# A change to a kernel

A Trainium2 kernel in raw Bass. Each change is traced through the code before it is run; then its result is given, and at the end why.

## The inputs

From the reference program:

~~~python
D_MODEL = 1024
BATCH = 1
SEQ = 1024
DEPTH = 1
N_HEADS = 8
QK_NOPE_DIM = 64
QK_ROPE_DIM = 32
QK_DIM = QK_NOPE_DIM + QK_ROPE_DIM
V_DIM = 64
Q_LORA = 256
KV_LORA = 256
ROPE_THETA = 10000.0
Q_BLOCK = 128
F_GROUPS = 4
F_GROUP_DIM = 128
F_DIM = F_GROUPS * F_GROUP_DIM
N_BRANCH = 2
IN_DIM = Q_LORA + KV_LORA + QK_ROPE_DIM + F_DIM + N_BRANCH * D_MODEL
SPLITS = (Q_LORA, Q_LORA + KV_LORA, Q_LORA + KV_LORA + QK_ROPE_DIM, Q_LORA + KV_LORA + QK_ROPE_DIM + F_DIM)
PEER_HEADS = 8
PEER_NKEYS = 128
PEER_EXPERTS = PEER_NKEYS * PEER_NKEYS
PEER_QDIM = 256
PEER_HALF = PEER_QDIM // 2
PEER_TOPK = 16
PEER_CHUNK = 128
DN_ALPHA = (2.0 * DEPTH) ** 0.25
DN_BETA = (8.0 * DEPTH) ** -0.25
LN_EPS = 1e-5
RMS_EPS = 1e-6
kernel_name = "hybrid_mla_fnet_peer_deepnorm_encoder"
_drawn_inputs = setup_inputs
def setup_inputs(seed: int = 0) -> dict:
    key = jax.random.key(seed)
    ks = jax.random.split(key, 24)
    f32 = jnp.float32
    def nrm(k, shape, scale):
        return jax.random.normal(k, shape, f32) * scale
    L = DEPTH
    return {
        'x': nrm(ks[0], (BATCH, SEQ, D_MODEL), 1.0),
        'ln0_g': 1.0 + nrm(ks[1], (D_MODEL,), 0.02),
        'ln0_b': nrm(ks[2], (D_MODEL,), 0.02),
        'w_in': nrm(ks[3], (L, D_MODEL, IN_DIM), D_MODEL ** -0.5),
        'b_in': nrm(ks[4], (L, IN_DIM), 0.02),
        'q_norm_g': 1.0 + nrm(ks[5], (L, Q_LORA), 0.02),
        'kv_norm_g': 1.0 + nrm(ks[6], (L, KV_LORA), 0.02),
        'w_uq': nrm(ks[7], (L, Q_LORA, N_HEADS * QK_DIM), Q_LORA ** -0.5),
        'w_uk': nrm(ks[8], (L, KV_LORA, N_HEADS * QK_NOPE_DIM), KV_LORA ** -0.5),
        'w_uv': nrm(ks[9], (L, KV_LORA, N_HEADS * V_DIM), DN_BETA * KV_LORA ** -0.5),
        'w_o_attn': nrm(ks[10], (L, N_HEADS * V_DIM, D_MODEL), (N_HEADS * V_DIM) ** -0.5),
        'w_fourier': nrm(ks[11], (L, F_DIM, D_MODEL), DN_BETA * F_DIM ** -0.5),
        'w_out': nrm(ks[12], (L, D_MODEL, D_MODEL), DN_BETA * D_MODEL ** -0.5),
        'b_out': nrm(ks[13], (L, D_MODEL), 0.02),
        'ln1_g': 1.0 + nrm(ks[14], (L, D_MODEL), 0.02),
        'ln1_b': nrm(ks[15], (L, D_MODEL), 0.02),
        'peer_w_q': nrm(ks[16], (L, D_MODEL, PEER_HEADS * PEER_QDIM), D_MODEL ** -0.5),
        'peer_keys': nrm(ks[17], (L, PEER_HEADS, 2, PEER_NKEYS, PEER_HALF), PEER_HALF ** -0.5),
        'peer_w_u': nrm(ks[18], (L, PEER_EXPERTS, D_MODEL), D_MODEL ** -0.5),
        'peer_w_v': nrm(ks[19], (L, PEER_EXPERTS, D_MODEL), DN_BETA),
        'ln2_g': 1.0 + nrm(ks[20], (L, D_MODEL), 0.02),
        'ln2_b': nrm(ks[21], (L, D_MODEL), 0.02),
    }
def setup_inputs(seed=0):
    import zlib
    import numpy as np
    out = dict(_drawn_inputs(seed))
    spreads = {}
    factors = {'b_in': 3.416, 'q_norm_g': 8.0, 'kv_norm_g': 8.0, 'ln2_g': 2.958, 'ln2_b': 2.748}
    for name, (base, spread) in spreads.items():
        noise = np.random.default_rng([zlib.crc32(name.encode()), seed]).standard_normal(out[name].shape)
        drawn = base * np.exp(spread * noise) if base else spread * noise
        out[name] = __import__('jax').numpy.asarray(drawn.astype(out[name].dtype))
    for name, factor in factors.items():
        out[name] = (out[name] * factor).astype(out[name].dtype)
    return out
~~~

## The kernel

This version passes the check below. Parts that the changes do not touch are left out, as marked.

~~~python
import math
from contextlib import ExitStack
import concourse.bass as bass
import numpy as np
from concourse import mybir
D = 1024
S = 1024
H, NOPE, ROPE, VD = 8, 64, 32, 64
QK = NOPE + ROPE
LORA = 256
FG, FD = 4, 128
PH, NK, HALF, TOPK = 8, 128, 128, 16
P = 128
ALPHA = 2.0 ** 0.25
LN_EPS, RMS_EPS = 1e-5, 1e-6
KD = D // P
TT = S // P
TILES = 2
GROUP = TILES * P
GROUPS = S // GROUP
SLOTS = PH * TOPK
# ... lines 22 to 34 stand in the diff
A0, A_PERIOD = 0, 5
M0, M_PERIOD = 85, 6
O0 = 133
# ... lines 38 to 43 left out
HAND1 = SLOTS - AHEAD - LEAD
HAND0 = STEPS - AHEAD - LEAD
assert T0 + T_PERIOD + IDS + 3 < HAND0 and T_PERIOD <= PSLOTS // 2 and T0 + PH * T_PERIOD <= STEPS
# ... lines 47 to 53 stand in the diff
    with ctx:
        def sb(name, shape, dt=fp32):
            return ctx.enter_context(nc.sbuf_tensor(name, shape, dt))
        def sem(name):
            return ctx.enter_context(nc.semaphore(name))
        hres_d = nc.dram_tensor("hres_spill", [S, D], fp32).ap()
        hT_d = nc.dram_tensor("hT_spill", [P, KD, S], fp32).ap()
        cqT_d = nc.dram_tensor("cqT_spill", [P, 2, S], fp32).ap()
        yT_d = nc.dram_tensor("yT_spill", [P, FG, S], fp32).ap()
        KT = sb("KT", [P, H, S])
        V = sb("V", [P, TT, H * VD])
        rows = sb("rows", [P, NU + NV, D])
        u_rows, v_rows = rows[:, 0:NU, :], rows[:, NU:NU + NV, :]
        wring = sb("wring", [P, NW, D])
        S2 = sb("S2", [P, TILES, 2 * PH, NK])
        hh = sb("hh", [P, 2 * TILES, D])
        h1_front, h1_peer = hh[:, 0:TILES, :], hh[:, TILES:2 * TILES, :]
        hT_g = sb("hT_g", [P, KD, GROUP])
        av = sb("av", [P, NAV, D])
        ln = sb("ln", [P, 4, D])
        keysT = sb("keysT", [P, 2 * PH, NK])
        yo = sb("yo", [P, 2, D])
        yT_g = yo[:, 0, :].rearrange("p (g t) -> p g t", g=FG)
        oT = yo[:, 1, :].rearrange("p (c t) -> p c t", c=4)
        cqT_g = sb("cqT_g", [P, 2, GROUP])
        o_sb = sb("o_sb", [P, H * VD])
        ybuf = sb("ybuf", [P, D])
# ... lines 81 to 85 left out
        bg = sb("bg", [P, 2, KD])
# ... lines 87 to 94 left out
        iota16 = sb("iota16", [P, TOPK])
# ... lines 96 to 98 left out
        dots = sb("dots", [P, 2, BATCH])
        act_out = sb("act_out", [P, 2, BATCH])
        coef = sb("coef", [P, 2, BATCH])
# ... lines 102 to 109 stand in the diff
        rq = small[:, 21:25]
        gqk = small[:, 25:29].rearrange("p (a b) -> p a b", b=2)
        bz = small[:, 29:33]
        bkr = small[:, 33:34]
        s2_flat = S2[:, :, :, :].rearrange("p t c n -> p t (c n)")
        probs, probsT = s2_flat[:, 0, 0:S], s2_flat[:, 0, S:2 * S]
        mT = s2_flat[:, 0, :].rearrange("p (c t) -> p c t", c=KD)
# ... lines 117 to 127 stand in the diff
        w_uv_sb = ln[:, 1, :].rearrange("p (k n) -> p k n", k=2)
        ln0 = KT[:, 0:3, :]
        h_t = KT[:, 3:5, :]
# ... lines 131 to 134 left out
        cqT_all = V[:, 4:8, :].rearrange("p a b -> p (a b)").rearrange("p (c t) -> p c t", c=2)
        ckvT_all = keysT[:, :, :].rearrange("p a b -> p (a b)").rearrange("p (c t) -> p c t", c=2)
        rope_all = yo[:, 0, :]
# ... lines 138 to 144 stand in the diff
        fA, fB = ps("fA", 1024), ps("fB", 1024)
        mB = ps("mB", 1024)
# ... lines 147 to 166 stand in the diff
        q_in, hT_in, yT_in, hres_in = (sem(n) for n in ("q_in", "hT_in", "yT_in", "hres_in"))
        w_in_s = [sem(f"w_landed{i}") for i in range(NW)]
        w_free = sem("w_free")
        q_ps, q_nope, q_rope, scores_ps, row_max, probs_sb, probsT_ps, probsT_sb, pv_ps = (
            sem(n) for n in ("q_ps", "q_nope", "q_rope", "scores_ps", "row_max", "probs_sb", "probsT_ps",
                             "probsT_sb", "pv_ps"))
        o_done, oT_ps, oT_sb = (sem(n) for n in ("o_done", "oT_ps", "oT_sb"))
        gates_sb, m_done = sem("gates_sb"), sem("m_done")
        var1, std1, h1_done, h1T_ps, h1T_sb = (
            sem(n) for n in ("var1", "std1", "h1_done", "h1T_ps", "h1T_sb"))
        qc_sb, s_ps, s_sb = (sem(n) for n in ("qc_sb", "s_ps", "s_sb"))
        gmax_done, gexp_done = sem("gmax_done"), sem("gexp_done")
        handed, h1_handed = sem("handed"), sem("h1_handed")
        u_in = [sem(f"u_landed{i}") for i in range(NU)]
        v_in = [sem(f"v_landed{i}") for i in range(NV)]
        u_free, scaled, y_read = sem("u_free"), sem("scaled"), sem("y_read")
        act_done, coef_done = sem("act_done"), sem("coef_done")
        av_free, yT_sb, y_ps = (sem(n) for n in ("av_free", "yT_sb", "y_ps"))
        var2, std2, out_ready, stored = (sem(n) for n in ("var2", "std2", "out_ready", "stored"))
        block = ctx.enter_context(nc.Block())
        def tok(t):
            return slice(t * P, (t + 1) * P)
# ... lines 189 to 201 left out
        def _(sp):
            def load(dst, src, s):
                sp.dma_start(dst, src).then_inc(s, 16)
            load(ident[:, :], ident_in, consts_in)
            load(x_t[:, 0, :], x[tok(0), :], x_in[0])
            for j in range(3):
                load(ln0[:, j, :], lnp[j:j + 1, :].to_broadcast([P, D]), ln0_in)
            load(blat, b_lat[0:1, :].to_broadcast([P, 512]), ln0_in)
# ... lines 210 to 222 stand in the diff
            sp.wait_ge(h0_done, TT)
            load(keys_sb, peer_keys.rearrange("c n d -> n c d"), keys_in)
            def stream(g):
                for c in range(CHUNKS):
                    sp.wait_ge(w_free, g * CHUNKS + c + 1)
                    n = 512 if c < WM0 else D
                    load(wring[:, c % NW, 0:n], wstream[c, :, 0:n], w_in_s[c % NW])
            sp.wait_ge(z_ps, 2 * FG)
            for g in range(GROUPS):
                stream(g)
        @block.gpsimd
        def _(pool):
            pool.wait_ge(ln0_in, 64)
            for i in range(TT):
# ... lines 237 to 241 left out
                nc.gpsimd.tensor_tensor(hres_t[:, i % 2, :], hres_t[:, i % 2, :], ln0[:, 2, :], ALU.add).then_inc(hres_sum, 1)
# ... lines 243 to 245 left out
            def gather_u(g, i):
# ... lines 247 to 251 left out
                pool.indirect_dma_start(
                    u_rows[:, ring(g, i, NU), :], None, peer_u,
                    bass.IndirectOffsetOnAxis(ap=ids_peer[:, t, s:s + 1], axis=0)).then_inc(u_in[ring(g, i, NU)], 16)
            def gather_v(g, i):
# ... lines 256 to 258 left out
                pool.indirect_dma_start(
                    v_rows[:, ring(g, i, NV), :], None, peer_v,
                    bass.IndirectOffsetOnAxis(ap=ids_peer[:, t, s:s + 1], axis=0)).then_inc(v_in[ring(g, i, NV)], 16)
# ... lines 262 to 272 left out
        def _(pe):
            mm = nc.tensor.matmul
# ... lines 275 to 279 left out
            for i in range(TT + 1):
# ... lines 281 to 295 left out
                if i < TT:
# ... lines 297 to 301 left out
                    for k in range(KD):
                        last = mm(m0[:, :], hT_all[:, k, tok(i)], w_lat_sb[:, k, :], start=k == 0, stop=k == KD - 1)
                    last.then_inc(lat_ps, 1)
            pe.wait_ge(w_z_in, 32)
            for n in range(2 * FG):
                g, half = divmod(n, 2)
                if positive(n - 3):
                    pe.wait_ge(z_sb, n - 3)
                for k in range(KD):
                    last = mm(banks[n % 4], w_z_sb[:, k, g * FD:(g + 1) * FD], hT_all[:, k, half * 512:(half + 1) * 512],
# ... lines 312 to 316 left out
            for half in range(2):
                for k in range(KD):
# ... lines 319 to 333 stand in the diff
                pair, half = divmod(n, 2)
                if positive(n - 1):
                    pe.wait_ge(k_sb, n - 1)
                for k in range(2):
                    last = mm((m0, m1)[n % 2][:, :], w_uk_sb[:, k, tok(pair)], ckvT_all[:, k, half * 512:(half + 1) * 512],
# ... lines 339 to 341 left out
            for i in range(TT):
                if positive(i - 1):
                    pe.wait_ge(v_sb, i - 1)
                for k in range(2):
                    last = mm((m0, m1)[i % 2][:, :], ckvT_all[:, k, tok(i)], w_uv_sb[:, k, :], start=k == 0, stop=k == 1)
# ... lines 347 to 349 left out
            for b in range(4):
                if positive(b - 1):
                    pe.wait_ge(keys_sbuf, b - 1)
                for j in range(4):
# ... lines 354 to 366 stand in the diff
            def front(g, m):
                for u in range(TILES * H):
                    a = A0 + A_PERIOD * u
                    qt, h = divmod(u, H)
                    if m == a and qt == 0:
# ... lines 372 to 385 left out
                        for k in range(2):
                            last = mm(m0[:, 0:GROUP], wring[:, (c0 + k) % NW, o:o + P], cqT_g[:, k, :],
# ... lines 388 to 432 left out
                for dc in range(KD):
                    a = M0 + M_PERIOD * dc
                    gb, yb = banks[dc % 2], banks[2 + dc % 2]
                    for j in range(2):
                        if m == a + 2 * j:
                            if dc == 0 and j == 0:
                                pe.wait_ge(hT_in, 16 + 16 * (g + 1))
# ... lines 440 to 470 left out
                for t in range(TILES):
                    if m == L0 + 4 + 4 * t:
                        pe.wait_ge(h1_done, g * TILES + t + 1)
                        for k in range(KD):
                            last = tr((fA, fB)[t][:, tok(k)], h1_front[:, t, tok(k)])
                        last.then_inc(h1T_ps, 1)
                for qc in range(2 * PH):
                    a = K0 + K_PERIOD * qc
                    if m == a:
# ... lines 480 to 487 left out
                        for k in range(KD):
                            last = mm(m0[:, (qc % 2) * GROUP:(qc % 2 + 1) * GROUP], w[:, tok(k)], hT_g[:, k, :],
                                      start=k == 0, stop=k == KD - 1)
                        last.then_inc(w_free, 1)
                    if m == a + 3:
# ... lines 493 to 495 left out
                        for t in range(TILES):
                            last = mm(m1[:, (qc % 2) * GROUP + t * P:(qc % 2) * GROUP + (t + 1) * P],
# ... lines 498 to 512 stand in the diff
                if i % SLOTS == 0 and positive(g * TILES + i // SLOTS):
                    pe.wait_ge(yT_sb, g * TILES + i // SLOTS)
                pe.wait_ge(scaled, NV + g * STEPS + i + 1)
                for k in range(KD):
                    last = mm(acc[:, tok(k)], av[:, i % NAV, tok(k)], ident[:, :], is_transpose=True,
                              start=i % SLOTS == 0 and k % 4 == 0, stop=i % SLOTS == SLOTS - 1, skip_group_check=True)
                last.then_inc(av_free, 1)
            def turn_back(g, t):
                pe.wait_ge(yT_sb, g * TILES + t + 1)
                pe.wait_ge((oT_sb, h1T_sb)[t], min(g + 2, GROUPS) * TILES)
                if positive(g * TILES + t):
                    pe.wait_ge(y_read, g * TILES + t)
                for k in range(KD):
                    last = mm(turned_to[t][:, tok(k)], ybuf[:, tok(k)], ident[:, :], is_transpose=True,
                              start=k % 4 == 0, stop=True, skip_group_check=True)
                last.then_inc(y_ps, 1)
            for m in range(STEPS):
                if has_slot(-1, m + LEAD, False):
                    peer(-1, m + LEAD)
                front(0, m)
                dft(m)
            for g in range(GROUPS):
                for m in range(STEPS):
# ... lines 536 to 545 stand in the diff
            def stats(n, src, var_ready):
                for half in range(2):
                    v.bn_stats(st[:, n, 6 * half:6 * half + 6], src[:, half * 512:(half + 1) * 512])
# ... lines 549 to 551 left out
                v.tensor_scalar(sd[:, n, 0:1], mv[:, n, 1:2], LN_EPS, None, ALU.add).then_inc(var_ready, 1)
            def normalise(n, dst, src, std_ready, count, gamma, beta, done):
                v.scalar_tensor_tensor(out=dst, in0=src, scalar=mv[:, n, 0:1], in1=gamma, op0=ALU.subtract, op1=ALU.mult)
                dve.wait_ge(std_ready, count)
                v.reciprocal(sd[:, n, 0:1], sd[:, n, 1:2])
                dve.drain()
                last = v.scalar_tensor_tensor(out=dst, in0=dst, scalar=sd[:, n, 0:1], in1=beta, op0=ALU.mult, op1=ALU.add)
# ... lines 559 to 563 left out
            def latents(i):
# ... lines 565 to 568 left out
                v.tensor_tensor(c, m0[:, :], blat, ALU.add).then_inc(lat_ms, 1)
                dve.drain()
                for j in range(2):
                    v.tensor_tensor_reduce(out=ybuf[:, j * LORA:(j + 1) * LORA], in0=c[:, j * LORA:(j + 1) * LORA],
                                           in1=c[:, j * LORA:(j + 1) * LORA], scale=1.0, scalar=0.0,
                                           op0=ALU.mult, op1=ALU.add, accum_out=rq[:, j:j + 1])
                dve.drain()
                v.tensor_scalar(rq[:, 0:2], rq[:, 0:2], 1.0 / LORA, RMS_EPS, ALU.mult, ALU.add).then_inc(lat_rms, 1)
# ... lines 577 to 585 left out
            for i in range(TT):
# ... lines 587 to 590 left out
                dve.drain()
                if i + 1 < TT:
                    stats0(i + 1)
# ... lines 594 to 599 stand in the diff
                dve.wait_ge(hres_out[i], 16 * (TT // 2))
            dve.wait_ge(h0T_ps, TT)
            for half in range(2):
                cols = slice(half * 512, (half + 1) * 512)
                dve.wait_ge(kr_ps, half + 1)
                bank = (m0, m1)[half]
                v.scalar_tensor_tensor(out=rope_tmp[64:96, 0:512], in0=bank[64:96, :], scalar=bkr[64:96, 0:1],
                                       in1=rope_all[64:96, cols], op0=ALU.add, op1=ALU.mult)
                v.scalar_tensor_tensor(out=ybuf[64:96, 0:512], in0=bank[96:128, :], scalar=bkr[96:128, 0:1],
                                       in1=rope_all[96:128, cols], op0=ALU.add, op1=ALU.mult)
                dve.drain()
# ... lines 611 to 623 stand in the diff
                v.tensor_copy(V[:, i, :], (m0, m1)[i % 2][:, :]).then_inc(v_sb, 1)
            for b in range(4):
# ... lines 626 to 634 stand in the diff
                v.max_index(idx16[:, 0:8], val16[:, 0:8], vals)
                dve.drain()
                v.match_replace(vals, val16[:, 0:8], vals, NEG)
# ... lines 638 to 641 left out
            def front(g, m):
                for u in range(TILES * H):
                    a = A0 + A_PERIOD * u
                    qt, h = divmod(u, H)
                    if m == a + 1 and qt == 0:
# ... lines 647 to 649 left out
                        v.tensor_tensor(prod[64:96, 0, :], m0[64:96, 0:GROUP], rope_g[64:96, :], ALU.mult)
                        v.tensor_tensor(prod[64:96, 1, :], m0[96:128, 0:GROUP], rope_g[96:128, :], ALU.mult)
                        dve.drain()
                        v.tensor_tensor(qT_g[64:96, h, :], prod[64:96, 0, :], prod[64:96, 1, :],
                                        ALU.add).then_inc(q_rope, 1)
# ... lines 655 to 676 left out
                for dc in range(KD):
                    if m == M0 + M_PERIOD * dc + 5:
# ... lines 679 to 683 left out
                        v.tensor_tensor(mT[:, dc, :], prod[:, 0, :], prod[:, 1, :], ALU.add).then_inc(m_done, 1)
# ... lines 685 to 697 left out
            def retrieve(g, t, m, t0, period):
# ... lines 699 to 713 left out
                for q in range(PAIRS):
                    a = t0 + period * (2 * q + 1) + IDS
                    heads, part = slice(2 * q, 2 * q + 2), slice(q * PSLOTS, (q + 1) * PSLOTS)
                    gates = gate_front[:, t, part].rearrange("p (h k) -> p h k", h=2)
                    if m == a:
# ... lines 719 to 721 left out
                        v.tensor_tensor(gates, cv[:, t, heads, :], cv[:, t, heads, 0:1].to_broadcast([P, 2, TOPK]),
                                        ALU.subtract).then_inc(gmax_done, 1)
# ... lines 724 to 740 left out
                    if m == a + 3:
                        dve.drain()
                        v.scalar_tensor_tensor(out=ids_peer[:, t, part], in0=cab[:, 0, :], scalar=float(NK),
                                               in1=cab[:, 1, :], op0=ALU.mult, op1=ALU.add).then_inc(handed, 1)
# ... lines 745 to 754 left out
            def dot(g, m, i):
# ... lines 756 to 769 left out
                v.tensor_tensor_reduce(out=row, in0=row, in1=h1, scale=1.0, scalar=0.0, op0=ALU.mult,
                                       op1=ALU.add, accum_out=dots[:, b, i % BATCH:i % BATCH + 1]).then_inc(u_free, 1)
            def coefs(g, k):
# ... lines 773 to 777 left out
                t, s0 = divmod(k * BATCH, SLOTS)
                v.tensor_tensor(coef[:, k % 2, :], act_out[:, k % 2, :], gate_peer[:, t, s0:s0 + BATCH],
                                ALU.mult).then_inc(coef_done, 1)
            def finish(g, t):
                dve.wait_ge(y_ps, g * TILES + t + 1)
                v.scalar_tensor_tensor(out=ybuf[:, :], in0=h1_peer[:, t, :], scalar=ALPHA, in1=turned_to[t][:, :],
                                       op0=ALU.mult, op1=ALU.add).then_inc(y_read, 1)
                dve.drain()
                stats(2, ybuf, var2)
            def finish_norm(g, t):
                normalise(2, ybuf[:, :], ybuf[:, :], std2, g * TILES + t + 1, ln[:, 2, :], ln[:, 3, :], out_ready)
                dve.drain()
            def peer(g, m, last):
                if has_slot(g, m + LEAD + AHEAD, last):
                    dot(g, m, m + LEAD + AHEAD)
# ... lines 793 to 810 stand in the diff
                    dve.wait_ge(ln_in, 64)
                peer(-1, m, False)
                front(0, m)
                dft(m)
            def group(g, last):
                for m in range(STEPS):
# ... lines 817 to 823 left out
                    if not last:
                        front(g + 1, m)
            for g in range(GROUPS - 1):
                group(g, False)
            group(GROUPS - 1, True)
        @block.scalar
        def _(act):
# ... lines 831 to 834 left out
            def load_queries(g):
                act.dma_start(cqT_g[:, :, :], cqT_d[:, :, bass.ds(g * GROUP, GROUP)]).then_inc(q_in, 16)
                act.dma_start(rope_g[64:128, :], rope_tab[:, bass.ds(g * GROUP, GROUP)]).then_inc(q_in, 16)
# ... lines 838 to 846 left out
            for i in range(TT + 1):
# ... lines 848 to 852 left out
                if i < TT:
                    act.wait_ge(h0T_ps, i + 1)
                    s.activation(hT_all[:, :, tok(i)], fA[:, :].rearrange("p (k t) -> p k t", k=KD),
                                 ACT.Copy).then_inc(h0T_sb, 1)
# ... lines 857 to 860 left out
                if i < TT:
                    act.wait_ge(hres_sum, i + 1)
                    act.dma_start(hres_d[tok(i), :], hres_t[:, i % 2, :]).then_inc(hres_out[i % 2], 16)
            act.drain()
            act.dma_start(hT_d, hT_all[:, :, :]).then_inc(hT_in, 16)
            act.dma_start(cqT_d, cqT_all).then_inc(stored, 16)
            for n in range(2 * FG):
                g, half = divmod(n, 2)
                act.wait_ge(z_ps, n + 1)
                s.activation(zT[:, g, half * 512:(half + 1) * 512], banks[n % 4], ACT.Identity,
# ... lines 871 to 880 stand in the diff
                act.wait_ge(k_ps, n + 1)
                for odd in range(2):
                    last = s.activation(KT[0:NOPE, 2 * pair + odd, half * 512:(half + 1) * 512],
                                        (m0, m1)[n % 2][odd * NOPE:(odd + 1) * NOPE, :], ACT.Copy)
                last.then_inc(k_sb, 1)
            for i in range(2):
                act.wait_ge(hres_out[i], 16 * (TT // 2))
# ... lines 888 to 896 stand in the diff
                    load_queries(g)
                for u in range(TILES * H):
                    a = A0 + A_PERIOD * u
                    qt, h = divmod(u, H)
                    if m == a + 1 and qt == 0:
                        act.wait_ge(q_ps, g * H + h + 1)
                        s.activation(qT_g[0:NOPE, h, :], m0[0:NOPE, 0:GROUP], ACT.Copy).then_inc(q_nope, 1)
# ... lines 904 to 909 left out
                    if h == H - 1 and m == a + 12:
                        act.wait_ge(oT_ps, g * TILES + qt + 1)
                        s.activation(oT[:, :, tok(qt)], m0[:, :].rearrange("p (c t) -> p c t", c=4),
                                     ACT.Copy).then_inc(oT_sb, 1)
                if m == A0 + A_PERIOD * (TILES * H - 1) + 3:
                    act.wait_ge(scores_ps, (g + 1) * TILES * H)
                    act.dma_start(hT_g[:, :, :], hT_d[:, :, bass.ds(g * GROUP, GROUP)]).then_inc(hT_in, 16)
# ... lines 917 to 932 left out
                for t in range(TILES):
# ... lines 934 to 936 left out
                    if m == L0 + 4 * t + 6:
                        act.wait_ge(h1T_ps, g * TILES + t + 1)
                        s.activation(hT_g[:, :, tok(t)], (fA, fB)[t][:, :].rearrange("p (k t) -> p k t", k=KD),
                                     ACT.Copy).then_inc(h1T_sb, 1)
                for qc in range(2 * PH):
                    a = K0 + K_PERIOD * qc
                    if m == a + 1:
# ... lines 944 to 946 left out
                        s.activation(qcT[:, qc % 2, :], m0[:, (qc % 2) * GROUP:(qc % 2 + 1) * GROUP],
                                     ACT.Copy).then_inc(qc_sb, 1)
                    if m == a + 4:
                        act.wait_ge(s_ps, g * 2 * PH + qc + 1)
                        s.activation(S2[:, :, qc, :],
                                     m1[:, (qc % 2) * GROUP:(qc % 2 + 1) * GROUP].rearrange("p (t n) -> p t n", t=TILES),
                                     ACT.Copy).then_inc(s_sb, 1)
                gate_exp(g, 0, m, T0, T_PERIOD)
            def gate_exp(g, t, m, t0, period):
                for q in range(PAIRS):
                    part = slice(q * PSLOTS, (q + 1) * PSLOTS)
                    if m == t0 + period * (2 * q + 1) + IDS + 1:
                        act.wait_ge(gmax_done, (g * TILES + t) * PAIRS + q + 1)
                        s.activation(gate_front[:, t, part], gate_front[:, t, part], ACT.Exp).then_inc(gexp_done, 1)
# ... lines 961 to 965 left out
            def scale(g, i):
# ... lines 967 to 972 left out
                s.activation(av[:, i % NAV, :], v_rows[:, ring(g, i, NV), :], ACT.Copy,
                             scale=coef[:, b, i % BATCH:i % BATCH + 1]).then_inc(scaled, 1)
            def evict(g, t):
                act.wait_ge(stored, 16 * (g * TILES + t) + 16)
                act.wait_ge(av_free, NAV + g * STEPS + (t + 1) * SLOTS)
                s.activation(ybuf[:, :], acc[:, :], ACT.Copy).then_inc(yT_sb, 1)
            def finish(g, t):
                act.wait_ge(var2, g * TILES + t + 1)
                s.activation(sd[:, 2, 1:2], sd[:, 2, 0:1], ACT.Sqrt).then_inc(std2, 1)
            def store(g, t):
# ... lines 983 to 998 stand in the diff
                        act.wait_ge(y_spilled[i], 16 * (FG // 2))
            def gelus(g, m, last):
                if m % BATCH == 2 and has_slot(g, m + LEAD + BATCH, last):
                    gelu(g, (m + LEAD) // BATCH + 1)
            for m in range(STEPS):
# ... lines 1004 to 1006 left out
                front(0, m)
                dft(m)
            def group(g, last):
                for m in range(STEPS):
# ... lines 1011 to 1017 left out
                    if not last:
                        front(g + 1, m)
# ... lines 1020 to 1028 left out
def kernel(**inputs):
# ... lines 1030 to 1036 left out
    swap = np.r_[ROPE // 2:ROPE, 0:ROPE // 2]
# ... lines 1038 to 1040 left out
    uq = np.concatenate([uq, uq[..., NOPE + swap]], axis=-1)
    chunks = []
    for half in range(2):
        for k in range(2):
            c = uq[k, :, 4 * half:4 * half + 4].reshape(P, 512)
            chunks.append(np.concatenate([c, c], axis=1))
    wo, wf = blocks(f["w_o_attn"][0]), blocks(f["w_fourier"][0])
    gw = blocks(w_in[:, g0:])
    for dc in range(KD):
        cols = slice(dc * P, (dc + 1) * P)
        for j in range(2):
            chunks.append(gw[:, :, j * D + dc * P:j * D + (dc + 1) * P].reshape(P, D))
        chunks.append(np.concatenate([wo[:, :, cols], wf[:, :, cols]], axis=1).reshape(P, D))
# ... lines 1054 to 1056 left out
        chunks.append(wq[:, :, qc * P:(qc + 1) * P].reshape(P, D))
    pos = np.arange(S, dtype=np.float32)
    inv = (1.0 / (np.float32(10000.0) ** (np.arange(0, ROPE, 2, dtype=np.float32) / ROPE))).astype(np.float32)
# ... lines 1060 to 1068 stand in the diff
    arrays = {
        "x": f["x"][0],
        "lnp": np.stack([f["ln0_g"], f["ln0_b"], f["b_out"][0], f["ln1_g"][0], f["ln1_b"][0],
# ... lines 1072 to 1074 left out
        "w_kr": blocks(np.concatenate([w_kr, w_kr[:, swap]], axis=1)),
        "b_lat": b_in[None, :kr0],
        "b_zT": b_in[z0:g0].reshape(FG, FD).T,
        "b_krT": np.concatenate([b_kr, b_kr[swap]])[:, None],
        "gqkv": np.stack([f["q_norm_g"][0].reshape(2, P), f["kv_norm_g"][0].reshape(2, P)]).transpose(2, 0, 1),
        "w_uk": blocks(f["w_uk"][0]),
        "w_uv": blocks(f["w_uv"][0]),
        "b_gate": b_in[g0:].reshape(2, KD, P).transpose(2, 0, 1),
        "wstream": np.stack(chunks),
        "peer_keys": f["peer_keys"][0].reshape(2 * PH, NK, HALF),
# ... lines 1085 to 1095 stand in the diff
    for name, a in arrays.items():
        a = np.ascontiguousarray(a)
        feeds[f"in_{name}"] = a
        args.append(nc.dram_tensor(f"in_{name}", a.shape, mybir.dt.from_np(a.dtype), kind="ExternalInput").ap())
    args.append(nc.dram_tensor("out_h", (S, D), mybir.dt.float32, kind="ExternalOutput").ap())
    layer_program(nc, *args)
    r = run_bass_kernel_spmd(nc, [feeds], core_ids=[0])
    return r.results[0]["out_h"].reshape(1, S, D)
~~~

## The check

Each version is built for the chip and then run in the instruction-level simulator with its race detector on. The run must end, and the outputs must be finite and agree with the reference within bounds. A version can fail by a data race, a semaphore race, a deadlock, NaN or inf, wrong values, a read of memory that it has not written, or a refusal by the build. The simulator fills memory that was never written with NaN and refuses most reads of bytes that still belong to an earlier tile.

## Change 1, to the kernel above

~~~diff
--- before.py
+++ after.py
@@ -22,13 +22,14 @@
 STEPS = TILES * SLOTS
 BATCH = 8
 AHEAD = 16
+DFT_PERIOD = 8
 LEAD = 40
 PAIRS = PH // 2
 PSLOTS = SLOTS // PAIRS
 NU = NV = 6
 NAV = 2
 NW = 4
-NDFT = 4
+EVEN, HALFK = S // 4 + 1, S // 4
 WQ0, WM0, WO0, WP0 = 0, 4, 4 + 3 * KD, 4 + 4 * KD
 CHUNKS = WP0 + 2 * PH
 NEG = -3.0e38
@@ -47,7 +48,7 @@
 assert R0 + R_PERIOD + IDS + 3 < HAND1 and R_PERIOD <= PSLOTS // 2 and R0 + PH * R_PERIOD < K0
 assert LEAD % BATCH == 0
 def layer_program(nc, x, lnp, w_lat, w_z, w_kr, b_lat, b_zT, b_krT, gqkv, w_uk, w_uv, b_gate, wstream,
-                  peer_keys, peer_u, peer_v, ident_in, dft_seq, dft_ch, rope_tab, iota_in, altern_in, out):
+                  peer_keys, peer_u, peer_v, ident_in, dft_mat, dft_ch, rope_tab, iota_in, mid_sign, out):
     fp32, i32, u32 = mybir.dt.float32, mybir.dt.int32, mybir.dt.uint32
     ALU, ACT, AX = mybir.AluOpType, mybir.ActivationFunctionType, mybir.AxisListType.X
     ctx = ExitStack()
@@ -102,8 +103,6 @@
         st = sb("st", [P, 3, 12])
         small = sb("small", [P, 34])
         nmax = small[:, 0:2]
-        altern = small[:, 2:3]
-        ymid = small[:, 3:7]
         gsum = small[:, 7:9]
         mv = small[:, 9:15].rearrange("p (a b) -> p a b", b=2)
         sd = small[:, 15:21].rearrange("p (a b) -> p a b", b=2)
@@ -117,11 +116,14 @@
         qT_g = hT_g
         onehot = sb("onehot", [P, PSLOTS, TOPK])
         hT_all = rows[:, 0:KD, :]
-        zcs = hT_all.rearrange("p t (g c) -> p t g c", g=FG)
+        zcs = rows[:, KD:KD + 4, :].rearrange("p a (b n) -> p (a b) n", b=2)
         zT = hh
+        fold = S2[:, :, :, :].rearrange("p t c n -> p (t c n)").rearrange("p (g n) -> p g n", g=FG)
+        zx = hh.rearrange("p g (x n) -> p g x n", x=4)
         w_lat_sb = S2[:, :, :, :].rearrange("p t c n -> p (t c n)").rearrange("p (k n) -> p k n", k=KD)
         w_z_sb = wring[:, :, :].rearrange("p a b -> p (a b)").rearrange("p (k n) -> p k n", k=KD)
-        dft_ring = ln[:, :, :].rearrange("p r (m n) -> p r m n", m=2)
+        dft_sb = ln[:, 2:4, :]
+        mid_sgn, mid_row = yo[0:1, 0, 0:EVEN], yo[0:1, 0, 512:1024]
         w_kr_sb = av[:, 0, 0:512].rearrange("p (k n) -> p k n", k=KD)
         dftc = av[:, 1, 0:2 * FD]
         w_uk_sb = ln[:, 0, :].rearrange("p (k n) -> p k n", k=2)
@@ -138,7 +140,6 @@
         keys_sb = hT_g[:, :, :].rearrange("p a b -> p (a b)").rearrange("p (c d) -> p c d", c=2 * PH)
         y_part = h1_peer
         rope_tmp = prod[:, :, :].rearrange("p a b -> p (a b)")
-        zsum = rope_tmp.rearrange("p (g c) -> p g c", g=FG)
         def ps(name, n):
             return ctx.enter_context(nc.psum_tensor(name, [P, n], fp32))
         acc = ps("acc", D)
@@ -147,20 +148,20 @@
         m0, m1 = mB[:, 0:512], mB[:, 512:1024]
         turned_to = (mB, fA)
         banks = (fA[:, 0:512], fA[:, 512:1024], fB[:, 0:512], fB[:, 512:1024])
-        cos_part, sin_part = acc[:, 0:512], acc[:, 512:1024]
+        cos_even, cos_odd = acc[:, 0:EVEN], acc[:, 512:512 + HALFK]
+        sin_both = acc[:, :].rearrange("p (b n) -> p b n", b=2)[:, :, HALFK:512]
         consts_in, ln0_in = sem("consts_in"), sem("ln0_in")
         x_in = [sem(f"x_in{i}") for i in range(2)]
         w_lat_in, w_z_in, w_kv_in, rope_in, keys_in, ln_in = (
             sem(n) for n in ("w_lat_in", "w_z_in", "w_kv_in", "rope_in", "keys_in", "ln_in"))
-        dft_in = [sem(f"dft_in{i}") for i in range(NDFT)]
+        dft_in, folded = sem("dft_in"), sem("folded")
         var0, std0, h0_done, hres_made, hres_sum, h0T_ps, h0T_sb = (sem(n) for n in ("var0", "std0", "h0_done", "hres_made", "hres_sum", "h0T_ps", "h0T_sb"))
         hres_out = [sem(f"hres_out{i}") for i in range(2)]
         lat_ps, lat_ms, lat_rms, lat_done, latT_ps, latT_sb = (
             sem(n) for n in ("lat_ps", "lat_ms", "lat_rms", "lat_done", "latT_ps", "latT_sb"))
         z_ps, z_sb, kr_ps, kr_sb, kr_all = (sem(n) for n in ("z_ps", "z_sb", "kr_ps", "kr_sb", "kr_all"))
         k_ps, k_sb, v_ps, v_sb = (sem(n) for n in ("k_ps", "k_sb", "v_ps", "v_sb"))
-        zc_ps, dft_used, y_mid, y_done = (sem(n) for n in ("zc_ps", "dft_used", "y_mid", "y_done"))
-        z_sum = sem("z_sum")
+        zc_ps, dft_used, sin_sb, y_done = (sem(n) for n in ("zc_ps", "dft_used", "sin_sb", "y_done"))
         zc_sb = [sem(f"zc_sb{i}") for i in range(2)]
         y_spilled = [sem(f"y_spilled{i}") for i in range(2)]
         keys_ps, keys_sbuf = sem("keys_ps"), sem("keys_sbuf")
@@ -210,13 +211,14 @@
             load(w_lat_sb, w_lat, w_lat_in)
             load(x_t[:, 1, :], x[tok(1), :], x_in[1])
             for dst, src in ((gqk[:, :, :], gqkv), (bz[:, :], b_zT), (bkr[64:128, :], b_krT),
-                             (bg[:, :, :], b_gate), (iota16[:, :], iota_in), (dftc, dft_ch), (altern[:, :], altern_in)):
+                             (bg[:, :, :], b_gate), (iota16[:, :], iota_in), (dftc, dft_ch), (mid_sgn, mid_sign)):
                 load(dst, src, consts_in)
             load(w_z_sb, w_z, w_z_in)
             load(w_kr_sb, w_kr, w_z_in)
             load(w_uk_sb, w_uk, w_kv_in)
             load(w_uv_sb, w_uv, w_kv_in)
             load(rope_all[64:128, :], rope_tab, rope_in)
+            load(dft_sb, dft_mat.rearrange("(h p) n -> p h n", p=P), dft_in)
             for i in range(2, TT):
                 sp.wait_ge(h0_done, i - 1)
                 load(x_t[:, i % 2, :], x[tok(i), :], x_in[i % 2])
@@ -319,15 +321,22 @@
                     last = mm((m0, m1)[half][64:128, :], w_kr_sb[:, k, :], hT_all[:, k, half * 512:(half + 1) * 512],
                               start=k == 0, stop=k == KD - 1)
                 last.then_inc(kr_ps, 1)
-            for n in range(TT * FG):
-                tt, g = divmod(n, FG)
-                if n == 0:
-                    pe.wait_ge(hT_in, 16)
-                if g == 0 or n == 0:
-                    pe.wait_ge(z_sb, 2 * FG)
+            for n in range(2 * FG):
+                g, pair = divmod(n, 2)
+                pe.wait_ge(folded, g + 1)
                 if positive(n - 3):
-                    pe.wait_ge(zc_sb[n % 2], n // 2 - 1)
-                mm(banks[n % 4][:, 0:2 * FD], zT[:, g, tok(tt)], dftc, start=True, stop=True).then_inc(zc_ps, 1)
+                    pe.wait_ge(zc_sb[n % 2], (n - 4) // 2 + 1)
+                for x in range(2):
+                    for half in range(2):
+                        o = (2 * x + half) * FD
+                        last = mm(banks[n % 4][:, o:o + FD], zx[:, g, 2 * pair + x, tok(half)],
+                                  dftc[:, pair * FD:(pair + 1) * FD], start=True, stop=True)
+                last.then_inc(zc_ps, 1)
+            pe.wait_ge(zc_sb[0], 3)
+            for g in range(FG):
+                last = mm(banks[0][0:1, g * FD:(g + 1) * FD], fold[:, g, HALFK:HALFK + 1], dftc[:, 0:FD],
+                          start=True, stop=True)
+            last.then_inc(zc_ps, 1)
             pe.wait_ge(w_kv_in, 32)
             pe.wait_ge(kr_sb, 2)
             for n in range(H):
@@ -354,13 +363,9 @@
                     last = tr((m0, m1)[b % 2][:, tok(j)], keys_sb[:, 4 * b + j, :])
                 last.then_inc(keys_ps, 1)
             pe.wait_ge(keys_sbuf, 4)
-            for e in range(2):
-                pe.wait_ge(zc_sb[e], TT * FG // 2)
-            pe.wait_ge(z_sum, 1)
-            for g in range(FG):
-                last = mm(m0[:, g:g + 1], zsum[:, g, :], altern[:, 0:1], start=True, stop=True)
-            last.then_inc(y_mid, 1)
-            pe.wait_ge(y_mid, 2)
+            pe.wait_ge(zc_sb[0], FG + 1)
+            pe.wait_ge(zc_sb[1], FG)
+            pe.wait_ge(dft_in, 16)
             def chunk(g, c):
                 pe.wait_ge(w_in_s[c % NW], g * (16 * CHUNKS // NW) + 16 * (c // NW + 1))
                 return wring[:, c % NW, :]
@@ -498,15 +503,18 @@
                                       qcT[:, qc % 2, tok(t)], keysT[:, qc, :], start=True, stop=True)
                         last.then_inc(s_ps, 1)
             def dft(m):
-                if m % 2 == 1 and m < 2 * TT * FG:
-                    n = m // 2
-                    g, tt = divmod(n, TT)
-                    if tt == 0 and g > 0:
+                g, step = divmod(m, DFT_PERIOD)
+                if g < FG and step == 1:
+                    if g > 0:
                         pe.wait_ge(y_done, g)
-                    pe.wait_ge(dft_in[n % NDFT], 16 * (n // NDFT + 1))
-                    for cs, part in enumerate((cos_part, sin_part)):
-                        last = mm(part, zcs[:, tt, g, cs * FD:(cs + 1) * FD], dft_ring[:, n % NDFT, cs, :],
-                                  start=tt == 0, stop=tt == TT - 1)
+                    for x, (first, count) in enumerate(((0, EVEN), (512, HALFK), (EVEN, HALFK - 1), (512 + HALFK, HALFK))):
+                        cols = slice(first, first + count)
+                        for half in range(2):
+                            o = (2 * (x % 2) + half) * FD
+                            last = mm(acc[:, cols], zcs[:, 2 * g + x // 2, o:o + FD], dft_sb[:, half, cols],
+                                      start=half == 0, stop=half == 1 and x > 0)
+                        if x == 0:
+                            mm(acc[:, cols], mid_row[:, g * FD:(g + 1) * FD], mid_sgn, start=False, stop=True)
                     last.then_inc(dft_used, 1)
             def peer(g, i):
                 g, i = slot_of(g, i)
@@ -536,10 +544,10 @@
                     for t in range(TILES):
                         if m + LEAD == (t + 1) * SLOTS + 1:
                             turn_back(g, t)
+                    if g + 1 < GROUPS:
+                        front(g + 1, m)
                     if has_slot(g, m + LEAD, g + 1 == GROUPS):
                         peer(g, m + LEAD)
-                    if g + 1 < GROUPS:
-                        front(g + 1, m)
         @block.vector
         def _(dve):
             v = nc.vector
@@ -594,6 +602,20 @@
                 if i >= 1:
                     latents(i - 1)
             latents(TT - 1)
+            for g in range(FG):
+                dve.wait_ge(z_sb, 2 * g + 2)
+                z, a, b = zT[:, g, :], fold[:, g, 0:S // 2 + 1], fold[:, g, S // 2:S]
+                v.tensor_copy(a[:, 0:S // 2 + 1:S // 2], z[:, 0:S // 2 + 1:S // 2])
+                v.tensor_tensor(a[:, 1:S // 2], z[:, 1:S // 2], z[:, S - 1:S // 2:-1], ALU.add)
+                v.tensor_tensor(b[:, 1:S // 2], z[:, 1:S // 2], z[:, S - 1:S // 2:-1], ALU.subtract)
+                dve.drain()
+                v.tensor_tensor(zx[:, g, 0, :], a[:, 0:HALFK], a[:, S // 2:HALFK:-1], ALU.add)
+                v.tensor_tensor(zx[:, g, 1, :], a[:, 0:HALFK], a[:, S // 2:HALFK:-1], ALU.subtract)
+                v.tensor_tensor(zx[:, g, 2, 0:1], b[:, HALFK:HALFK + 1], b[:, HALFK:HALFK + 1], ALU.subtract)
+                v.tensor_tensor(zx[:, g, 2, 1:HALFK], b[:, 1:HALFK], b[:, S // 2 - 1:HALFK:-1], ALU.subtract)
+                v.tensor_copy(zx[:, g, 3, 0:1], b[:, HALFK:HALFK + 1])
+                v.tensor_tensor(zx[:, g, 3, 1:HALFK], b[:, 1:HALFK], b[:, S // 2 - 1:HALFK:-1],
+                                ALU.add).then_inc(folded, 1)
             dve.wait_ge(rope_in, 16)
             dve.wait_ge(consts_in, 16 * 8)
             for i in range(2):
@@ -611,13 +633,11 @@
                 v.tensor_tensor(KT[64:96, 0, cols], rope_tmp[64:96, 0:512], ybuf[64:96, 0:512],
                                 ALU.add).then_inc(kr_sb, 1)
                 dve.drain()
-            for n in range(0, TT * FG, 2):
-                tt, g = divmod(n, FG)
+            for n in range(0, 2 * FG, 2):
                 dve.wait_ge(zc_ps, n + 1)
-                v.tensor_copy(zcs[:, tt, g, :], banks[n % 4][:, 0:2 * FD]).then_inc(zc_sb[0], 1)
-            dve.wait_ge(zc_sb[0], TT * FG // 2)
-            dve.wait_ge(zc_sb[1], TT * FG // 2)
-            v.reduce_sum(zsum, zcs[:, :, :, 0:FD].rearrange("p t g c -> p g c t"), AX).then_inc(z_sum, 1)
+                v.tensor_copy(zcs[:, n, :], banks[n % 4]).then_inc(zc_sb[0], 1)
+            dve.wait_ge(zc_ps, 2 * FG + 1)
+            v.tensor_copy(mid_row, banks[0][0:1, :]).then_inc(zc_sb[0], 1)
             dve.wait_ge(stored, 16)
             for i in range(TT):
                 dve.wait_ge(v_ps, i + 1)
@@ -626,9 +646,6 @@
                 dve.wait_ge(keys_ps, b + 1)
                 v.tensor_copy(keysT[:, 4 * b:4 * b + 4, :].rearrange("p a b -> p (a b)"),
                               (m0, m1)[b % 2][:, :]).then_inc(keys_sbuf, 1)
-            dve.wait_ge(y_mid, 1)
-            v.tensor_copy(ymid[:, :], m0[:, 0:FG]).then_inc(y_mid, 1)
-            dve.drain()
             def topk(vals, val16, idx16):
                 v.max(val16[:, 0:8], vals)
                 dve.drain()
@@ -793,18 +810,19 @@
                 if m % BATCH == 5 and has_slot(g, m + LEAD + BATCH, last):
                     coefs(g, (m + LEAD) // BATCH + 1)
             def dft(m):
-                if m % (2 * TT) == 2 * TT - 1 and m < 2 * TT * FG:
-                    g = m // (2 * TT)
-                    dve.wait_ge(dft_used, TT * (g + 1))
+                g, step = divmod(m, DFT_PERIOD)
+                if g < FG and step == 3:
+                    dve.wait_ge(sin_sb, g + 1)
                     if g >= 2:
                         dve.wait_ge(y_spilled[g % 2], 16)
                     y = y_part[:, g % 2, :]
-                    v.tensor_copy(y[:, S // 2:S // 2 + 1], ymid[:, g:g + 1])
-                    v.tensor_copy(ybuf[:, 0:512], sin_part)
-                    dve.drain()
-                    v.tensor_tensor(y[:, 0:512], cos_part, ybuf[:, 0:512], ALU.add)
-                    v.tensor_tensor(y[:, S - 1:S // 2:-1], cos_part[:, 1:512], ybuf[:, 1:512],
-                                    ALU.subtract).then_inc(y_done, 1)
+                    even, odd = cos_even[:, 1:HALFK], cos_odd
+                    sin_even, sin_odd = ybuf[:, 1:HALFK], ybuf[:, HALFK:2 * HALFK]
+                    v.tensor_copy(y[:, 0:S // 2 + 1:S // 2], cos_even[:, 0:EVEN:HALFK])
+                    v.tensor_tensor(y[:, 2:S // 2:2], even, sin_even, ALU.add)
+                    v.tensor_tensor(y[:, S - 2:S // 2:-2], even, sin_even, ALU.subtract)
+                    v.tensor_tensor(y[:, 1:S // 2:2], odd, sin_odd, ALU.add)
+                    v.tensor_tensor(y[:, S - 1:S // 2:-2], odd, sin_odd, ALU.subtract).then_inc(y_done, 1)
                     dve.drain()
             for m in range(STEPS):
                 if m == L0:
@@ -871,10 +889,9 @@
                              bias=bz[:, g:g + 1]).then_inc(z_sb, 1)
             act.wait_ge(stored, 16)
             load_queries(0)
-            for n in range(1, TT * FG, 2):
-                tt, g = divmod(n, FG)
+            for n in range(1, 2 * FG, 2):
                 act.wait_ge(zc_ps, n + 1)
-                s.activation(zcs[:, tt, g, :], banks[n % 4][:, 0:2 * FD], ACT.Copy).then_inc(zc_sb[1], 1)
+                s.activation(zcs[:, n, :], banks[n % 4], ACT.Copy).then_inc(zc_sb[1], 1)
             act.wait_ge(kr_sb, 2)
             for n in range(H):
                 pair, half = divmod(n, 2)
@@ -888,9 +905,6 @@
             act.wait_ge(hT_in, 16)
             act.wait_ge(kr_all, H - 1)
             act.wait_ge(v_ps, TT)
-            for n in range(NDFT):
-                act.dma_start(dft_ring[:, n, :, :],
-                              dft_seq[:, tok(n), :].rearrange("m p n -> p m n")).then_inc(dft_in[n], 16)
             def front(g, m):
                 if m == 0 and positive(g):
                     act.wait_ge(handed, (g * TILES - 1) * PAIRS)
@@ -983,16 +997,15 @@
                 act.wait_ge(out_ready, g * TILES + t + 1)
                 act.dma_start(out[bass.ds(g * GROUP + t * P, P), :], ybuf[:, :]).then_inc(stored, 16)
             def dft(m):
-                n = m // 2 - 1 + NDFT
-                if m % 2 == 0 and NDFT <= n < TT * FG:
-                    act.wait_ge(dft_used, n - NDFT + 1)
-                    act.dma_start(dft_ring[:, n % NDFT, :, :],
-                                  dft_seq[:, tok(n % TT), :].rearrange("m p n -> p m n")).then_inc(dft_in[n % NDFT], 16)
-                if m % (2 * TT) == 1 and 0 < m // (2 * TT) <= FG:
-                    g = m // (2 * TT) - 1
+                g, step = divmod(m, DFT_PERIOD)
+                if g < FG and step == 2:
+                    act.wait_ge(dft_used, g + 1)
+                    s.activation(ybuf[:, 0:2 * HALFK].rearrange("p (b n) -> p b n", b=2), sin_both,
+                                 ACT.Copy).then_inc(sin_sb, 1)
+                if g < FG and step == 4:
                     act.wait_ge(y_done, g + 1)
                     act.dma_start(yT_d[:, g, :], y_part[:, g % 2, :]).then_inc(y_spilled[g % 2], 16)
-                if m == 2 * TT * FG + 2:
+                if m == DFT_PERIOD * FG:
                     for j in range(4):
                         act.dma_start(ln[:, j, :], lnp[3 + j:4 + j, :].to_broadcast([P, D])).then_inc(ln_in, 16)
                     for i in range(2):
@@ -1060,9 +1073,14 @@
     ang = (pos[None, :] * inv[:, None]).astype(np.float32)
     cos, sin = np.cos(ang), np.sin(ang)
     rope = np.concatenate([cos, cos, -sin, sin]).astype(np.float32)
-    n = np.arange(S)
-    w = 2 * math.pi * ((n[:, None] * n[None, :]) % S) / S
-    dft_seq = np.stack([np.cos(w), np.sin(w)])[:, :, :S // 2].astype(np.float32)
+    n = np.arange(S // 4)
+    even, odd = np.arange(0, S // 2 + 1, 2), np.arange(1, S // 2, 2)
+    def turn(rows, cols):
+        return 2 * math.pi * ((rows[:, None] * cols[None, :]) % S) / S
+    sin_rows = np.r_[S // 4, 1:S // 4]
+    dft_mat = np.concatenate([np.cos(turn(n, even)), np.sin(turn(n, even[1:-1])), np.cos(turn(n, odd)),
+                              np.sin(turn(sin_rows, odd))], axis=1).astype(np.float32)
+    mid_sign = np.cos(turn(np.array([S // 4]), even)).astype(np.float32)
     c = np.arange(FD)
     w = 2 * math.pi * ((c[:, None] * c[None, :]) % FD) / FD
     dft_ch = (np.concatenate([np.cos(w), -np.sin(w)], axis=1) / math.sqrt(S * FD)).astype(np.float32)
@@ -1085,11 +1103,11 @@
         "peer_u": f["peer_w_u"][0],
         "peer_v": f["peer_w_v"][0],
         "ident_in": np.eye(P, dtype=np.float32),
-        "dft_seq": dft_seq,
+        "dft_mat": dft_mat,
         "dft_ch": dft_ch,
         "rope_tab": rope,
         "iota_in": np.tile(np.arange(TOPK, dtype=np.float32), (P, 1)),
-        "altern_in": (1.0 - 2.0 * (np.arange(P) % 2)).astype(np.float32)[:, None],
+        "mid_sign": mid_sign,
     }
     nc = bacc.Bacc("TRN2", target_bir_lowering=False, num_devices=1, dynamic_dma_scratch_size=4096)
     args, feeds = [], {}
~~~

### Trace

1. Hunks in order.
- Constants: NDFT is dropped; DFT_PERIOD=8, EVEN=257 and HALFK=256 are added.
- Parameters: dft_mat and mid_sign replace dft_seq and altern_in.
- Views: zcs moves to rows 8..11 as [P,8,512]. fold is laid on S2, zx on hh (as zT is), dft_sb on ln rows 2..3, and mid_sgn/mid_row on partition 0 of yo. zsum goes.
- PSUM views: cos_even, cos_odd and sin_both on acc.
- Semaphores: a single dft_in, plus folded and sin_sb; y_mid and z_sum go.
- SP: loads mid_sgn and dft_sb.
- PE: new channel loop over `2 * FG`, a mid row, no y_mid block, a new dft, and front before peer in the group loop.
- DVE: fold loop, new zcs copies, new dft.
- ACT: new zcs copies, the dft ring load removed, sin copy, ln load at m=32.
- Host: new tables.

2. Is the folding arithmetic right? a[n]=z[n]+z[1024-n] for n=1..511, with a[0]=z[0] and a[512]=z[512]. b is fold 512..1023 and writes only 513..1023, so a[512] survives. For even k the cosine is symmetric under n→512-n, giving a[0:256] + a[512..257], 256 elements each; a[256] is left over with weight cos(πk/2), which is `mid_sign`. For odd k the difference is used and a[256] has weight 0. For the sine, even k takes b[n]-b[512-n] with row 0 zero. Odd k takes the sum, with b[256] in row 0 and `sin_rows[0]` = 256. The identities hold.

3. Do the table columns match? 257+255+256+256 = 1024. The dft tuples start at 0, 512, 257 and 768, in the host order cos even, cos odd, sin even, sin odd: `(EVEN, HALFK - 1)` is 257..511 and `512 + HALFK` is 768. zcs index 2g+x//2 with offset (2*(x%2)+half)*128 matches the producer's `o = (2 * x + half) * FD`. The outputs y[2:512:2] and y[1022:512:-2] have 255 elements, and the odd pair 256. These close.

4. Does `start` in acc harm a partial sum? x=0 finishes in bank 0, including the mid matmul with start=False, before x=2 starts in the same bank. The Trainium skill's PSUM page says `first_mm` clears bits over the bank but not data, so the finished cos_even stays. Bank 1 goes likewise with x=1 and x=3. The K=1 mid matmul takes [1,128] and [1,257], giving [128,257]: legal.

5. Is sin_both read only where written? It covers acc 256..511 and 768..1023. Column 256 is the last cosine and lands in ybuf[0], which nothing reads, since sin_even begins at 1. ACT waits `dft_used`, DVE waits `sin_sb`, and PE waits `y_done` before the next g. Trips: g=0 runs at m=1,2,3,4; g=2 at m=17..20, with y_spilled[0]≥16; g=3 at m=25..28. The ln load at m=32 follows ACT's wait for dft_used≥4, and w_uk/w_uv readers lie behind k_ps and v_ps. Closed.

6. Is the zx overwrite of zT safe? Both are hh[:,g,:]. The fold reads of z precede `dve.drain()`, then zx is written; PE reads after `folded`. y_part (hh rows 2..3) is written at m=3, after DVE's `dve.wait_ge(zc_ps, 2 * FG + 1)`, which follows all PE reads. S2 as w_lat_sb was last read before z_ps, and z_sb follows z_ps on ACT. Closed.

7. Do the zc counts hold? n=4 waits zc_sb[0]≥1, n=5 zc_sb[1]≥1, n=6 zc_sb[0]≥2, n=7 zc_sb[1]≥2: each is the copy of n-4. The mid row waits zc_sb[0]≥3 (n=0,2,4), so bank 0 is free of n=4. The ends are FG+1=5 and FG=4. zc_ps reaches 9. The counts agree.

8. What did the removed `pe.wait_ge(z_sb, 2 * FG)` protect? The z loop writes `banks[n % 4]` for n=0..7, and ACT reads `banks[n % 4]` into zT before `then_inc(z_sb, 1)`. So z n=4,5,6,7 leave banks 0..3 under ACT reads, released only at z_sb 5, 6, 7 and 8. The new loop writes banks 0..3 again at n=0..3. What does PE know then? Its z loop waits z_sb n-3, at most 4 at n=7. The new wait is `pe.wait_ge(folded, g + 1)`.

9. Does folded carry z_sb far enough? DVE's loop waits `z_sb` ≥ 2g+2. n=0 waits folded≥1, so z_sb≥2; with PE's own wait the known floor is 4. Bank 0 needs 5. n=1 writes bank 1 and needs 6. n=2 and n=3 wait folded≥2, so z_sb≥4, and need 7 and 8. `positive(n - 3)` adds no wait until n=4. From n=4 on, zc_sb comes from DVE after its whole fold loop (z_sb≥8), or from ACT after its z loop, so only n=0..3 are exposed.

10. Could the kr block between supply the order? Its printed matmuls write m0/m1 and increment kr_ps; the waits printed after it come later than zc. Lines 312 to 316 are left out and sit between the z loop and kr. The old code waited for z_sb 8 at n=0, after kr, which is the place this order came from. On the printed lines ACT's read for z n=4 (bank 0) and PE's write for zc n=0 (bank 0, all partitions) have no edge. In time, sixteen kr matmuls and the fold make an actual overlap unlikely, but no semaphore excludes it. The PSUM page asks for PSUM to be guarded by bank × quadrant.

11. Is hT_in's removed PE wait missed? It guarded zcs over hT_all; zcs is now rows 8..11, disjoint from rows 0..7. v gathers into rows 6..11 follow `handed`-side work far after m=28, though their waits are left out. mid_row and mid_sgn lie on partition 0, rope_all on 64..127, so they do not meet. mid_sgn lands under consts_in, which DVE waits for at 16*8 before its zcs copies. Closed on the printed part.

12. Does front before peer on PE cause a cycle? peer waits `scaled`, and moving it after front lets PE serve front sooner; the turn_back calls still precede both. No printed wait makes front(g+1,m) depend on peer(g,m+LEAD). No cycle is seen.

13. Weighing: arithmetic, shapes, counts and memory views close. The one fault is the lost ordering of banks 0..3 between ACT's last four z reads and PE's first four zc writes. It is first met at zc n=0, bank 0. An ordering-based detector is expected to report it. The remaining doubt is a wait in the left-out lines, or a detector that judges by actual overlap. The forecast is a data race in PSUM.

Verdict before the run: it fails with a data race (chance of passing: 33 in 100).

### Result

The version failed with a data race.

~~~text
PsumBankConflict: PSUM bank conflict (core 0): PE WRITE(fA) and the earlier Activation READ(fA) both use PSUM bank 2, partitions 0-31, and nothing orders them: the earlier instruction is Activation instruction #71 and engine PE is only synchronized with Activation instructions through #70.
Prior Instruction I-29322 : ACT Activation wait:S[z_ps]>=5 out=[dt.float32@hh_set+2048:[[4096, 128], [1, 512]]] in=[dt.float32@fA_set:[[1024, 128], [1, 512]], dt.float32@small_set+31:[[34, 128], [1, 1]], 1, 0] func=ActivationFunctionType.Identity  update:S[z_sb]++1
Current Instruction I-9079 :  PE Matmult wait:S[folded]>=1 out=[dt.float32@fA_set:[[1024, 128], [1, 128]]] in=[dt.float32@av_set+1024:[[2048, 128], [1, 128]], dt.float32@hh_set:[[4096, 128], [1, 128]]] start_tensor_calc=True stop_tensor_calc=True tile_size=(128, 128) tile_position=(0, 0) 
~~~

## Trying a fix

Steps 8 and 9 found it: the prior Activation's `z_ps` ≥ 5 and `hh_set+2048` are z n=4, reading `banks[0]`; the Matmult's `folded` ≥ 1 is zc n=0. Synchronization through #70 is `z_sb` ≥ 4; #71 needs 5. One wait for 8 covers all four banks.

~~~diff
--- before.py
+++ after.py
@@ -322,4 +322,5 @@
                               start=k == 0, stop=k == KD - 1)
                 last.then_inc(kr_ps, 1)
+            pe.wait_ge(z_sb, 2 * FG)
             for n in range(2 * FG):
                 g, pair = divmod(n, 2)
~~~

All eight ACT reads of the z banks now precede the first zc write, so banks 0 to 3 are covered. ACT's z loop needs only `z_ps`, which PE has already raised to 8, so the wait adds no cycle. The remaining risk is a second fault the first one hid: the new views of `rows` and `S2` against left-out lines, or `front` before `peer` on PE. A pass is more likely than not. Chance of passing: 77 in 100.

The patched version passed the check.

The run confirms that the one wait gives the order, and that no second fault stood behind it in the simulator; the patched version was not run on a chip. It cures the fault without undoing the change. `2 * FG` is more than the 5 that n=0 needs, so an overlap of the first zc writes with the last z reads is given up. The forecast's remaining risk pointed at left-out lines. Moving `front` before `peer` was not tested alone.

## Why change 1 failed

The rule that decides the case is in the Trainium skill's PSUM page: two engines that use one bank × quadrant must be ordered by a semaphore. A wait that holds for earlier trips of a loop does not order the later reads of the same banks.

In the passing kernel `if g == 0 or n == 0:` with `pe.wait_ge(z_sb, 2 * FG)` protected these lines, and the change removed it with the old loop. An actual overlap raises `PSUM_COLLISION`, and the colliding read mostly returns wrong data; whether the accesses overlap on a chip depends on timing.

The trace in hindsight. Steps 8 and 9 decided it, and their counts hold.

A detail of step 3 is false. It gives the host order as cos even, cos odd, sin even, sin odd; `dft_mat` is concatenated as cos even, sin even, cos odd, sin odd. Step 3's order is the one in which the dft tuples visit the columns, and its starts 0, 512, 257 and 768 are right for that order, so its conclusion stands.

Step 10 rested partly on the left-out lines 312 to 316; the message shows that they give no such order. Step 11 left the waits of the v gathers to unseen lines, and step 12 saw no cycle only in printed waits. The patched version's pass settles both for the simulator, along with the folding arithmetic, tables, acc banks and views of steps 2 to 7.

To carry over. When a rewritten loop reuses PSUM banks of an earlier loop and drops a wait, count, at the first write to each bank, the evacuations that all the engine's waits up to there imply, and compare them with the last access to that bank by another engine.
